# A change to a kernel

A Trainium2 kernel in raw Bass for eight cores. Each change is traced through the code before it is run; then its result is given, and at the end why.

## The reference

~~~python
import jax, jax.numpy as jnp
from jax import lax
import numpy as np
D_MODEL = 1024
BATCH = 4
SEQ = 4096
DEPTH = 2
PLE_DIM = 256
POOL_WINDOWS = (2, 4, 8, 16)
N_POOL_GROUPS = 4
POOL_WIDTH = D_MODEL
POOL_GROUP_DIM = POOL_WIDTH // N_POOL_GROUPS
SGU_WIDTH = D_MODEL
SGU_CHUNK = 128
SGU_GROUPS = 8
SGU_GROUP_DIM = SGU_WIDTH // SGU_GROUPS
N_BRANCH = 2
IN_WIDTH = POOL_WIDTH + 2 * SGU_WIDTH + N_BRANCH * D_MODEL
D_FF = 4 * D_MODEL
EPS = 1e-6
kernel_name = "hybrid_pool_sgu_gated_block"
def rmsnorm(x, g):
    xf = x.astype(jnp.float32)
    y = xf * lax.rsqrt(jnp.mean(xf * xf, axis=-1, keepdims=True) + EPS)
    return (y * g.astype(jnp.float32)).astype(x.dtype)
def layernorm(x, g, b):
    xf = x.astype(jnp.float32)
    mu = jnp.mean(xf, axis=-1, keepdims=True)
    xc = xf - mu
    y = xc * lax.rsqrt(jnp.mean(xc * xc, axis=-1, keepdims=True) + EPS)
    return (y * g.astype(jnp.float32) + b.astype(jnp.float32)).astype(x.dtype)
def pool_mixer(z, pool_w, pool_scale):
    B, S, _ = z.shape
    zf = z.astype(jnp.float32).reshape(B, S, N_POOL_GROUPS, POOL_GROUP_DIM)
    c = jnp.cumsum(zf, axis=1)
    t = jnp.arange(S)
    outs = []
    for gi, w in enumerate(POOL_WINDOWS):
        cg = c[:, :, gi]
        lagged = jnp.pad(cg, ((0, 0), (w, 0), (0, 0)))[:, :S]
        cnt = jnp.minimum(t + 1, w).astype(jnp.float32)[None, :, None]
        outs.append((cg - lagged) / cnt)
    pooled = (jnp.stack(outs, axis=2) - zf).astype(z.dtype)
    mixed = jnp.einsum('bsgc,gcd->bsgd', pooled, pool_w)
    return mixed.reshape(B, S, POOL_WIDTH) * pool_scale
def sgu_mixer(u, v, ln_g, ln_b, w_s, b_s):
    B, S, _ = v.shape
    n_chunks = S // SGU_CHUNK
    vn = layernorm(v, ln_g, ln_b).reshape(B, n_chunks, SGU_CHUNK, SGU_GROUPS, SGU_GROUP_DIM)
    causal = jnp.tril(jnp.ones((SGU_CHUNK, SGU_CHUNK), dtype=bool))
    ws = jnp.where(causal[None], w_s, jnp.zeros_like(w_s))
    mixed = jnp.einsum('hts,bcshd->bcthd', ws, vn) + b_s.T[None, None, :, :, None]
    return u * mixed.reshape(B, S, SGU_WIDTH)
def setup_inputs(seed: int = 0) -> dict:
    key = jax.random.key(seed)
    ks = jax.random.split(key, 24)
    def nrm(k, shape, scale):
        return jax.random.normal(k, shape, jnp.float32) * scale
    def gain(k, shape):
        return 1.0 + 0.05 * jax.random.normal(k, shape, jnp.float32)
    L, D = DEPTH, D_MODEL
    return {
        "x": nrm(ks[0], (BATCH, SEQ, D), 1.0),
        "p": nrm(ks[1], (DEPTH, BATCH, SEQ, PLE_DIM), 1.0),
        "pre_mix_g": gain(ks[2], (L, D)),
        "w_in": nrm(ks[3], (L, D, IN_WIDTH), D ** -0.5),
        "b_in": nrm(ks[4], (L, IN_WIDTH), 0.02),
        "pool_w": nrm(ks[5], (L, N_POOL_GROUPS, POOL_GROUP_DIM, POOL_GROUP_DIM), POOL_GROUP_DIM ** -0.5),
        "pool_scale": gain(ks[6], (L, POOL_WIDTH)),
        "sgu_ln_g": gain(ks[7], (L, SGU_WIDTH)),
        "sgu_ln_b": nrm(ks[8], (L, SGU_WIDTH), 0.02),
        "sgu_w_s": nrm(ks[9], (L, SGU_GROUPS, SGU_CHUNK, SGU_CHUNK), SGU_CHUNK ** -0.5),
        "sgu_b_s": 1.0 + 0.1 * jax.random.normal(ks[10], (L, SGU_GROUPS, SGU_CHUNK), jnp.float32),
        "w_pa": nrm(ks[11], (L, POOL_WIDTH, D), POOL_WIDTH ** -0.5),
        "w_pb": nrm(ks[12], (L, SGU_WIDTH, D), SGU_WIDTH ** -0.5),
        "w_o": nrm(ks[13], (L, D, D), D ** -0.5),
        "post_mix_g": gain(ks[14], (L, D)),
        "pre_ffn_g": gain(ks[15], (L, D)),
        "w_ff1": nrm(ks[16], (L, D, D_FF), D ** -0.5),
        "w_ff2": nrm(ks[17], (L, D_FF, D), D_FF ** -0.5),
        "post_ffn_g": gain(ks[18], (L, D)),
        "w_ple_gate": nrm(ks[19], (L, D, D), D ** -0.5),
        "w_ple_proj": nrm(ks[20], (L, PLE_DIM, D), PLE_DIM ** -0.5),
        "post_ple_g": gain(ks[21], (L, D)),
    }
def reference(x, p, pre_mix_g, w_in, b_in, pool_w, pool_scale, sgu_ln_g, sgu_ln_b, sgu_w_s,
              sgu_b_s, w_pa, w_pb, w_o, post_mix_g, pre_ffn_g, w_ff1, w_ff2, post_ffn_g,
              w_ple_gate, w_ple_proj, post_ple_g):
    B, S, D = x.shape
    for i in range(DEPTH):
        h = rmsnorm(x, pre_mix_g[i])
        proj = h @ w_in[i] + b_in[i]
        z = proj[..., :POOL_WIDTH]
        uv = jax.nn.gelu(proj[..., POOL_WIDTH:POOL_WIDTH + 2 * SGU_WIDTH])
        gates = jax.nn.sigmoid(proj[..., POOL_WIDTH + 2 * SGU_WIDTH:]).reshape(B, S, N_BRANCH, D)
        u, v = uv[..., :SGU_WIDTH], uv[..., SGU_WIDTH:]
        ya = pool_mixer(z, pool_w[i], pool_scale[i]) @ w_pa[i]
        yb = sgu_mixer(u, v, sgu_ln_g[i], sgu_ln_b[i], sgu_w_s[i], sgu_b_s[i]) @ w_pb[i]
        merged = gates[:, :, 0] * ya + gates[:, :, 1] * yb
        x = x + rmsnorm(merged @ w_o[i], post_mix_g[i])
        h = rmsnorm(x, pre_ffn_g[i])
        f = jnp.square(jax.nn.relu(h @ w_ff1[i])) @ w_ff2[i]
        x = x + rmsnorm(f, post_ffn_g[i])
        gate = jax.nn.sigmoid(x @ w_ple_gate[i])
        e = p[i] @ w_ple_proj[i]
        x = x + rmsnorm(gate * e, post_ple_g[i])
    return x
~~~

## The kernel

This version passes the check below. Parts that the changes do not touch are left out, as marked.

~~~python
import numpy as np
import concourse.bass as bass
import concourse.mybir as mybir
from contextlib import ExitStack
from concourse.bass_utils import run_bass_kernel_spmd
F32 = mybir.dt.float32
BF16 = mybir.dt.bfloat16
AF = mybir.ActivationFunctionType
ALU = mybir.AluOpType
D = 1024
L = 2
NCORES = 8
OWN = 2048
HALO = 128
NTOK = OWN + HALO
TT = 512
NTILE = 4
OWN0 = 32
COLS = OWN0 + TT
EPS = 1e-6
NBLK = 36
NCONST = L * 96 + 128 + 80
NWBUF = 4
BLK = 4096
SHORT_POOLW, SHORT_PROJ = 10, 34
V_PREMIX, V_POSTMIX, V_PREFFN, V_POSTFFN, V_POSTPLE, V_PSCALE, V_LNG, V_LNB = range(8)
POOL_WINDOWS = (2, 4, 8, 16)
SHORT_BLKS = (SHORT_POOLW, SHORT_PROJ)
SEM_NS = 90.0
TABLE_NS = 1300.0
HOLD_NS = 400.0
SWITCH_NS = 2500.0
ROUNDS = 8
NS_COL = 0.417
class Res:
    __slots__ = ("w", "rs", "const")
    def __init__(self, const=False):
        self.w = None
        self.rs = []
        self.const = const
class Op:
    __slots__ = ("i", "eng", "fns", "ns", "deps", "sem", "inc", "table", "nominal", "late", "tok", "users",
                 "left", "ready", "end", "due")
    def __init__(self, i, eng, fns, ns, deps, sem, inc, table, nominal, late):
        self.i, self.eng, self.fns, self.ns, self.deps = i, eng, fns, ns, deps
        self.sem, self.inc, self.table, self.nominal, self.late = sem, inc, table, nominal, late
        self.tok = None
        self.users = []
        self.left = 0
        self.ready = 0.0
        self.end = 0.0
        self.due = 0.0
class Prog:
    ENG = ("pe", "act", "dve", "pool", "sp")
    FREE = ("act", "dve")
    def __init__(self):
        self.ops = []
        self.semh = {}
        self.clock = 0.0
        self.spans = []
        self.q = {k: [] for k in self.ENG}
    def add_sem(self, key, handle):
        self.semh[key] = handle
    def _record(self, eng, fns, ns, reads, writes, sem, inc, table=None, late=0.0):
        deps = set()
        for r in reads:
# ... lines 67 to 83 left out
    def op(self, eng, ns, fn, reads=(), writes=(), table=None, late=0.0):
        return self._record(eng, [fn], ns, reads, writes, eng, 1, table, late)
    def group(self, fns, ns, reads=(), writes=()):
        return self._record("pe", fns, ns, reads, writes, "pe", 1)
    def dma(self, eng, sem, fn, ns, reads=(), writes=()):
        return self._record(eng, [fn], ns, reads, writes, sem, 16)
    def _links(self):
        for o in self.ops:
            o.users = []
        for o in self.ops:
            for d in o.deps:
                d.users.append(o)
# ... lines 96 to 187 left out
        def may(o):
            if o.table is None or o.table == table:
                return o.ready
            return max(o.ready, table_end + HOLD_NS)
# ... lines 192 to 248 left out
    def build(self, final_eng, final):
# ... lines 250 to 255 left out
        for k in self.ENG:
            seen = {}
            q = self.q[k]
            for o in order[k]:
                self._waits(k, o.deps, seen, q)
                q.extend(o.fns[:-1])
                s = self.semh[o.sem]
                q.append(lambda e, fn=o.fns[-1], s=s, n=o.inc: fn(e).then_inc(s, n))
            if k == final_eng:
                self._waits(k, final, seen, q)
    def _waits(self, k, deps, seen, q):
        need = {}
        for d in deps:
            key, val = d.tok
            if key == "pe" and k == "pe":
                continue
            if seen.get(key, 0) >= val:
                continue
            if need.get(key, 0) < val:
                need[key] = val
        for key, val in need.items():
            seen[key] = val
            s = self.semh[key]
            q.append(lambda e, s=s, val=val: e.wait_ge(s, val))
def R(n, const=False):
    return [Res(const) for _ in range(n)]
def act_ns(n, psum, ptrs=0):
    return (136.0 if psum else 190.0) + 0.833 * n + 93.0 * ptrs
def dve_ns(n, psum, rate=1.0):
    return (115.0 if psum else 185.0) + 1.042 * n / rate
def build_nc():
    nc = bass.Bass("TRN2", target_bir_lowering=False)
    xT = nc.dram_tensor("xT", [128, 8, NTOK], F32, kind="ExternalInput").ap()
    pT = nc.dram_tensor("pT", [L, 128, 2, NTOK], F32, kind="ExternalInput").ap()
    wst = nc.dram_tensor("wst", [L, NBLK, 128, BLK], F32, kind="ExternalInput").ap()
    cpack_d = nc.dram_tensor("cpack", [128, NCONST], F32, kind="ExternalInput").ap()
    bvrow_d = nc.dram_tensor("bvrow", [2, L * 1024], F32, kind="ExternalInput").ap()
    wsT_d = nc.dram_tensor("wsT", [128, L * 1024], F32, kind="ExternalInput").ap()
    bsbc_d = nc.dram_tensor("bsbc", [128, L * 1024], F32, kind="ExternalInput").ap()
    outT = nc.dram_tensor("outT", [128, 8, OWN], F32, kind="ExternalOutput").ap()
    P = Prog()
    with ExitStack() as es:
        def sb(name, shape, dt):
            return es.enter_context(nc.sbuf_tensor(name, shape, dt))
        WB = sb("WB", [128, NWBUF, BLK], BF16)
        BF = sb("BF", [128, 1024], F32)
        WSB = sb("WSB", [128, 1024], BF16)
        VB2 = sb("VB2", [2, L * 1024], BF16)
        CPACK = sb("CPACK", [128, NCONST], F32)
        CV = CPACK[:, 0:L * 64]
        BIN = CPACK[:, L * 64:L * 96]
        CM = CPACK[:, L * 96:L * 96 + 128]
        PC = CPACK[:, L * 96 + 128:NCONST]
        ONEB = sb("ONEB", [128, 128], BF16)
        ONEF = sb("ONEF", [128, 128], F32)
        EPSC = sb("EPSC", [128, 1], F32)
        EPSD = sb("EPSD", [128, 1], F32)
        TMP = sb("TMP", [128, 3, 528], F32)
        S1 = sb("S1", [128, COLS], F32)
        S2 = sb("S2", [128, COLS], F32)
        ZH = sb("ZH", [128, L, 8, 16], F32)
        T16 = sb("T16", [128, 16], F32)
        ST = sb("ST", [128, 2, 2, 6], F32)
        MVA = sb("MVA", [128, 2, 5, 2], F32)
        RSTD = sb("RSTD", [128, 2, 5], F32)
        NMR = sb("NMR", [128, 2, 5], F32)
        PS = es.enter_context(nc.psum_tensor("PS", [128, 8, 512], F32))
        for key in Prog.ENG + ("cst", "bv", "ws", "bs", "xh", "f0", "f1", "f2", "f3") + tuple("w%d" % i for i in range(NWBUF)):
            P.add_sem(key, es.enter_context(nc.semaphore("s_" + key)))
        rW, rPS, rTMP, rST = R(NWBUF), R(8), R(3), R(2)
        rBF, rWSB, rVB2, rS1, rS2, rT16 = (Res() for _ in range(6))
        rZH = [R(8) for _ in range(L)]
        rC, rOne = Res(), Res()
        rRSTD, rNMR = Res(), Res()
        class Stream:
            def __init__(self, s):
                self.s = s
                n = "AB"[s]
                self.xoff = 16 if s == 0 else 32
                self.X = sb("X" + n, [128, 8, COLS - self.xoff], F32)
                self.rX = R(8)
                self.off, self.U, self.rU, self.cb = [], [], [], []
                for i in range(7):
                    off = (0 if i in (0, 6) else 16) if s == 0 else 32
                    self.off.append(off)
                    self.rU.append(R(8))
                    self.cb.append((COLS - off) * 2)
                both = sb("U56" + n, [128, 8 * (2 * COLS - self.off[5] - self.off[6])], BF16)
                w5 = 8 * (COLS - self.off[5])
                for i in range(7):
                    if i == 5:
                        self.U.append(both[:, 0:w5])
                    elif i == 6:
                        self.U.append(both[:, w5:w5 + 8 * (COLS - self.off[6])])
                    else:
                        self.U.append(sb("U%d%s" % (i, n), [128, 8 * (COLS - self.off[i])], BF16)[:, :])
                self.RB = sb("RB" + n, [128, COLS - self.xoff], F32)
                self.rRB = Res()
# ... lines 354 to 358 left out
                for key in ("x", "o", "p", "e0", "e1"):
                    P.add_sem(key + n, es.enter_context(nc.semaphore("s_" + key + n)))
            def u(self, i, c, a, b):
                w = COLS - self.off[i]
                o = self.off[i]
                return self.U[i][:, c * w + a - o: c * w + b - o]
            def rr(self, i, b0, b1):
                cb = self.cb[i]
                return self.rU[i][b0 // cb: (b1 - 1) // cb + 1]
            def flat(self, i, b0, n, dt=F32):
                ap = self.U[i][:, b0 // 2: b0 // 2 + n * (2 if dt == F32 else 1)]
                return ap.bitcast(F32) if dt == F32 else ap
            def f(self, units, c, a, b, nch=1):
# ... lines 372 to 377 left out
                if nch == 1:
                    return ap[:, q, a - o: b - o], res
                return ap[:, q:q + nch, a - o: b - o], res
            def x(self, c, a, b):
                return self.X[:, c, a - self.xoff: b - self.xoff]
            def rb(self, a, b):
                return self.RB[:, a - self.xoff: b - self.xoff]
        SA, SB = Stream(0), Stream(1)
# ... lines 386 to 388 left out
        STREAMS = (SA, SB)
        psn = [0]
        def banks(n):
            b = psn[0]
            if b + n > 8:
                b = 0
            psn[0] = (b + n) % 8
            return list(range(b, b + n))
        tmn = [0]
        def tmp():
            t = tmn[0]
            tmn[0] = (t + 1) % 3
            return t
        def blocks(a, b):
            n = b - a
            if n <= 512:
                return [(a, n)]
            h = n // 2
            return [(a, h), (a + h, h)]
        def ps(bks, cbl):
            w = cbl[0][1]
            if len(bks) == 1:
                return PS[:, bks[0], 0:w]
            return PS[:, bks[0]:bks[0] + 2, 0:w]
        def sv(ap, cbl):
            return ap if len(cbl) == 1 else ap.rearrange("p (b w) -> p b w", b=2)
        stream = [(l, j) for _ in range(NTILE // 2) for l in range(L) for j in range(NBLK)]
        wstate = {"issued": 0, "cons": 0}
        def w_issue(behind=()):
            i = wstate["issued"]
            if i >= len(stream):
                return
            l, j = stream[i]
            b = i % NWBUF
            n = 2048 if j in SHORT_BLKS else BLK
            P.dma("pool", "w%d" % b,
                  lambda e: e.dma_start(out=WB[:, b, 0:n], in_=wst[l, j, :, 0:n]), 1.6 * n, reads=list(behind), writes=[rW[b]])
            wstate["issued"] += 1
        def w_take(n):
            i = wstate["cons"]
            wstate["cons"] += n
            return [(i + j) % NWBUF for j in range(n)]
        def cv(l, vi, c):
            col = (l * 8 + vi) * 8 + c
            return CV[:, col:col + 1]
        P.dma("sp", "cst", lambda e: e.dma_start(out=CPACK[:], in_=cpack_d), 700.0, writes=[rC])
        P.op("dve", 100.0, lambda e: e.memset(ONEB[:], 1.0), writes=[rOne])
        P.op("dve", 100.0, lambda e: e.memset(ONEF[:], 1.0), writes=[rOne])
        P.op("dve", 100.0, lambda e: e.memset(EPSC[:], EPS), writes=[rOne])
        P.op("act", 200.0, lambda e: e.activation(out=EPSD[:], in_=EPSC[:], func=AF.Ln), reads=[rOne], writes=[Res()], table="ln")
        rC.const = rOne.const = True
        XH = SA.flat(5, 0, 1024).rearrange("p (c t) -> p c t", c=8)
        rXH = SA.rr(5, 0, 4096)
        HH = SA.flat(2, 4224, 1024, BF16).rearrange("p (c t) -> p c t", c=8)
        rHH = SA.rr(2, 4224, 6272)
        SQH = SA.flat(3, 2112, 1024, BF16).rearrange("p (c t) -> p c t", c=8)
        rSQH = SA.rr(3, 2112, 4160)
        RBH = SA.flat(3, 4224, 128)
        rRBH = SA.rr(3, 4224, 4736)
        NTH = SA.flat(1, 4224, 1024, BF16)
        rNTH = SA.rr(1, 4224, 6272)
        VTH = SA.flat(4, 4224, 1024)
        rVTH = SA.rr(4, 4224, 8320)
        def load_x(S, t):
            a = OWN0 if t else 16
            c0 = HALO + t * TT - (OWN0 - a)
            n = COLS - a
            P.dma("sp", "xA" if S.s == 0 else "xB", lambda e: e.dma_start(
                out=S.X[:, :, a - S.xoff: COLS - S.xoff], in_=xT[:, :, c0:c0 + n]), 12000.0, writes=S.rX)
        def load_first():
            for d in range(4):
# ... lines 460 to 467 left out
        def load_x_early(S, t):
            c0 = HALO + t * TT
            for h in range(2):
                i = 5 + h
                o = S.off[i]
                ap = S.U[i][:, :].bitcast(F32).rearrange("p (c t) -> p c t", c=4)
                P.dma("sp", "e%d" % h + "AB"[S.s], lambda e, h=h, ap=ap, o=o: e.dma_start(
                    out=ap[:, :, OWN0 - o: COLS - o], in_=xT[:, 4 * h:4 * h + 4, c0:c0 + TT]), 6000.0, writes=S.rU[i])
# ... lines 476 to 514 left out
        def tail_ones(sq, rsq, cbl):
            bks = banks(len(cbl))
            for dc in range(8):
                fns = [lambda e, bk=bk, dc=dc, c0=c0, w=w: e.matmul(
                    PS[:, bk, 0:w], ONEB[:], sq(dc, c0, c0 + w), start=(dc == 0), stop=(dc == 7))
                    for bk, (c0, w) in zip(bks, cbl)]
                P.group(fns, sum(w for _, w in cbl) * NS_COL, reads=[rOne] + rsq(dc), writes=[rPS[bk] for bk in bks])
            return bks
        def rsqrt_of(dst, rdst, bks, cbl):
            n = sum(w for _, w in cbl)
            P.op("act", act_ns(n, True, 1), lambda e: e.activation(
                out=sv(dst, cbl), in_=ps(bks, cbl), func=AF.Ln, bias=EPSC[:, 0:1], scale=1.0 / D),
                reads=[rPS[bk] for bk in bks] + [rOne], writes=[rdst], table="ln")
            P.op("act", act_ns(n, False), lambda e: e.activation(out=dst, in_=dst, func=AF.Exp, scale=-0.5),
                 reads=[rdst], writes=[rdst], table="ln")
        class Pass:
            def __init__(self, S, st, l):
                self.S, self.l = S, l
                self.t = 2 * st + S.s
# ... lines 534 to 541 left out
            def sq(self, dc, a, b):
                return self.S.u(1, dc, a, b)
            def rsq(self, dc):
                return [self.S.rU[1][dc]]
            def xin(self, dc, a, b):
                if self.early:
                    return self.S.f((5, 6), dc, a, b)
                return self.S.x(dc, a, b), [self.S.rX[dc]]
            def premix_squares(self):
                a, b = (16, COLS) if self.halo else (OWN0, COLS)
                for dc in range(8):
                    xi, rx = self.xin(dc, a, b)
                    P.op("act", act_ns(b - a, False), lambda e, dc=dc, xi=xi: e.activation(
                        out=self.sq(dc, a, b), in_=xi, func=AF.Square), reads=rx, writes=self.rsq(dc))
# ... lines 556 to 566 left out
            def halo_norm(self):
# ... lines 568 to 581 left out
                P.op("dve", dve_ns(128, False), lambda e: e.tensor_copy(out=h3[:, :, 0:16], in_=HH[:, :, 96:112]),
                     reads=rHH, writes=S.rU[0])
            def fm(self, b, rhs, rrhs, nk, evac, cbl=None, fis=range(4), kstride=512, kouter=False, perk=False,
                   after=None):
                cbl = cbl or self.cbs
                n = sum(w for _, w in cbl)
                fis = list(fis)
                def mm(bk, k, fi, c0, w):
                    return lambda e: e.matmul(PS[:, bk, 0:w], WB[:, b, k * kstride + fi * 128: k * kstride + (fi + 1) * 128],
                                              rhs(k, c0, c0 + w), start=(k == 0), stop=(k == nk - 1))
                if kouter:
                    per = 4 // len(cbl)
                    for s0 in range(0, len(fis), per):
                        sub = fis[s0:s0 + per]
                        bkm = {fi: banks(len(cbl)) for fi in sub}
                        allb = [rPS[bk] for fi in sub for bk in bkm[fi]]
                        for k in range(nk):
                            fns = [mm(bkm[fi][ci], k, fi, c0, w) for fi in sub for ci, (c0, w) in enumerate(cbl)]
                            P.group(fns, n * len(sub) * NS_COL, reads=[rW[b]] + rrhs(k), writes=allb)
                            if k % 2 and k < nk - 1:
                                yield
                        for fi in sub:
                            evac(fi, bkm[fi])
                        yield
                    return
                for idx, fi in enumerate(fis):
                    bks = banks(len(cbl))
                    wr = [rPS[bk] for bk in bks]
                    step = 1 if (perk and idx == 0) else 8
                    for k0 in range(0, nk, step):
                        ks = range(k0, k0 + step)
                        fns = [mm(bks[ci], k, fi, c0, w) for k in ks for ci, (c0, w) in enumerate(cbl)]
                        P.group(fns, n * step * NS_COL, reads=[rW[b]] + [r for k in ks for r in rrhs(k)], writes=wr)
                        if k0 + step < nk and (k0 + step) % 8 == 0:
                            yield
                    evac(fi, bks)
                    if after is not None:
                        after(fi)
                    yield
            def h(self, k, a, b):
                return self.S.u(0, k, a, b)
            def rh(self, k):
                return [self.S.rU[0][k]]
            def z_half(self, b, half):
                S = self.S
                def evac(fi, bks):
                    slot = S.zn % S.zslots
                    S.zn += 1
                    w = COLS - S.zoff
                    b0 = slot * w * 4
                    self.pool_chunk(half * 4 + fi, S.flat(6, b0, w), S.rr(6, b0, b0 + w * 4), bks)
                yield from self.fm(b, self.h, self.rh, 8, evac, cbl=self.zcbs)
                w_done(S)
# ... lines 635 to 675 left out
            def vt(self, c):
                S = self.S
                i, b0 = (5, c * 4096) if c < 2 else (6, (c - 2) * 4096)
                return S.flat(i, b0, 1024), S.rr(i, b0, b0 + 4096)
            def chunks(self):
                return ([-1] if (self.halo and self.l == 0) else []) + [0, 1, 2, 3]
            def v_stage(self, bs):
                S, l = self.S, self.l
                for c in self.chunks():
# ... lines 685 to 714 left out
            def v_normed(self):
                S = self.S
                for c in self.chunks():
# ... lines 718 to 722 left out
                    P.op("act", act_ns(1024, False, 2), lambda e, c=c, src=src, dst=dst: e.activation(
                        out=dst, in_=src, func=AF.Identity, scale=S.RSTD[:, c + 1:c + 2], bias=S.NMR[:, c + 1:c + 2]),
                        reads=rs + [rRSTD, rNMR], writes=rd)
            def in_half(self, b, unit, func, table, bcol, half, after=None):
                S, l = self.S, self.l
                x0, x1 = self.r
                def evac(fi, bks):
                    fc = half * 4 + fi
                    col = l * 32 + bcol + fc
                    P.op("act", act_ns(self.n, True, 1), lambda e: e.activation(
                        out=sv(S.u(unit, fc, x0, x1), self.cbs), in_=ps(bks, self.cbs), func=func,
                        bias=BIN[:, col:col + 1]), reads=[rPS[bk] for bk in bks] + [rC], writes=[S.rU[unit][fc]],
                        table=table)
                yield from self.fm(b, self.h, self.rh, 8, evac, kouter=(unit == 3 and half == 0), after=after)
                w_done(S)
            def u_half(self, b, half):
                return self.in_half(b, 3, AF.Gelu_apprx_tanh, "gelu", 8, half)
            def ga_half(self, b, half):
                return self.in_half(b, 4, AF.Sigmoid, "sigmoid", 16, half)
            def gb_half(self, b, half):
                return self.in_half(b, 5, AF.Sigmoid, "sigmoid", 24, half,
                                    after=lambda fi: self.sgu_head(half * 4 + fi))
            def sgu_gate(self, h, src, rs, a, b):
                S, l = self.S, self.l
                tb = tmp()
                n = b - a
                bf = BF[:, h * 128:(h + 1) * 128]
                if n == 512:
                    out = TMP[:, tb, 0:n].rearrange("p (a t) -> p a t", a=4)
                    in0 = src.rearrange("p (a t) -> p a t", a=4)
                    in1 = bf.unsqueeze(1).broadcast_to([128, 4, 128])
                else:
                    out, in0, in1 = TMP[:, tb, 0:n], src, bf[:, 128 - n:128]
                P.op("dve", dve_ns(n, True), lambda e: e.scalar_tensor_tensor(
                    out=out, in0=in0, scalar=cv(l, V_LNG, h), in1=in1, op0=ALU.mult, op1=ALU.add),
                    reads=rs + [rC, rBF], writes=[rTMP[tb]])
                P.op("dve", dve_ns(n, False), lambda e: e.tensor_tensor(
                    out=S.u(3, h, a, b), in0=TMP[:, tb, 0:n], in1=S.u(3, h, a, b), op=ALU.mult),
                    reads=[rTMP[tb], S.rU[3][h]], writes=[S.rU[3][h]])
            def sgu_halo(self):
                bk = banks(1)[0]
                fns = [lambda e, h=h: e.matmul(
                    PS[:, bk, h * 16:(h + 1) * 16], NTH[:, h * 128:(h + 1) * 128],
                    WSB[:, h * 128 + 112:(h + 1) * 128], start=True, stop=True) for h in range(8)]
                P.group(fns, 600.0, reads=rNTH + [rWSB], writes=[rPS[bk]])
                for h in range(8):
                    self.sgu_gate(h, PS[:, bk, h * 16:(h + 1) * 16], [rPS[bk]], 16, 32)
            def sgu_head(self, h):
                S = self.S
                bk = banks(1)[0]
                fns = [lambda e, c=c: e.matmul(
                    PS[:, bk, c * 128:(c + 1) * 128], S.flat(2, c * 2048 + h * 256, 128, BF16),
                    WSB[:, h * 128:(h + 1) * 128], start=True, stop=True) for c in range(4)]
                P.group(fns, 512 * NS_COL, reads=S.rU[2] + [rWSB], writes=[rPS[bk]])
                self.sgu_gate(h, PS[:, bk, 0:512], [rPS[bk]], OWN0, COLS)
            def pm_stage(self, b4):
                S, l = self.S, self.l
                a, b = self.r
                for gi in range(8):
                    g, dh = gi // 2, gi % 2
                    bks = banks(len(self.cbs))
                    fns = []
                    for cc in range(2):
                        for bk, (c0, w) in zip(bks, self.cbs):
                            o0 = (g * 2 + cc) * 256 + dh * 128
                            fns.append(lambda e, bk=bk, o0=o0, g=g, cc=cc, c0=c0, w=w: e.matmul(
                                PS[:, bk, 0:w], WB[:, b4, o0:o0 + 128], S.u(1, 2 * g + cc, c0, c0 + w),
                                start=(cc == 0), stop=(cc == 1)))
                    P.group(fns, 2 * self.n * NS_COL, reads=[rW[b4], S.rU[1][2 * g], S.rU[1][2 * g + 1]],
                            writes=[rPS[bk] for bk in bks])
                    rp = [rPS[bk] for bk in bks]
                    out = sv(S.u(0, gi, a, b), self.cbs)
                    if gi % 2 == 0:
                        P.op("dve", dve_ns(self.n, True), lambda e, bks=bks, gi=gi, out=out: e.tensor_scalar(
                            out=out, in0=ps(bks, self.cbs), scalar1=cv(l, V_PSCALE, gi), scalar2=None, op0=ALU.mult),
                            reads=rp + [rC], writes=[S.rU[0][gi]])
                    else:
                        P.op("act", act_ns(self.n, True, 1), lambda e, bks=bks, gi=gi, out=out: e.activation(
                            out=out, in_=ps(bks, self.cbs), func=AF.Identity, scale=cv(l, V_PSCALE, gi)),
                            reads=rp + [rC], writes=[S.rU[0][gi]])
                    if gi % 4 == 3:
                        yield
                w_done(S)
            def pa_half(self, blk, half):
                S = self.S
                a, b = self.r
                def evac(fi, bks):
                    oc = half * 4 + fi
                    ga = sv(S.u(4, oc, a, b), self.cbs)
                    P.op("dve", dve_ns(self.n, True), lambda e: e.tensor_tensor(
                        out=ga, in0=ps(bks, self.cbs), in1=ga, op=ALU.mult),
                        reads=[rPS[bk] for bk in bks] + [S.rU[4][oc]], writes=[S.rU[4][oc]])
                yield from self.fm(blk, self.h, self.rh, 8, evac, perk=(half == 0))
                w_done(S)
            def pb_half(self, blk, half):
                S = self.S
                a, b = self.r
                def evac(fi, bks):
                    oc = half * 4 + fi
                    gb = S.u(5, oc, a, b)
                    P.op("dve", dve_ns(self.n, True), lambda e: e.tensor_tensor(
                        out=sv(gb, self.cbs), in0=ps(bks, self.cbs), in1=sv(gb, self.cbs), op=ALU.mult),
                        reads=[rPS[bk] for bk in bks] + [S.rU[5][oc]], writes=[S.rU[5][oc]])
                    P.op("dve", dve_ns(self.n, False, 2), lambda e: e.tensor_tensor(
                        out=gb, in0=gb, in1=S.u(4, oc, a, b), op=ALU.add),
                        reads=[S.rU[5][oc], S.rU[4][oc]], writes=[S.rU[5][oc]])
                yield from self.fm(blk, lambda k, c0, c1: S.u(3, k, c0, c1), lambda k: [S.rU[3][k]], 8, evac,
                                   perk=(half == 0))
                w_done(S)
            def evac_O(self, units, oc, bks, vi):
                S, l = self.S, self.l
                a, b = self.r
                rp = [rPS[bk] for bk in bks]
                o, ro = S.f(units, oc, a, b)
                P.op("act", act_ns(self.n, True), lambda e: e.activation(
                    out=sv(self.sq(oc, a, b), self.cbs), in_=ps(bks, self.cbs), func=AF.Square),
                    reads=rp, writes=self.rsq(oc) + rp)
                if oc % 2:
                    P.op("act", act_ns(self.n, True, 1), lambda e: e.activation(
                        out=sv(o, self.cbs), in_=ps(bks, self.cbs), func=AF.Identity, scale=cv(l, vi, oc)),
                        reads=rp + [rC], writes=ro)
                else:
                    P.op("dve", dve_ns(self.n, True), lambda e: e.tensor_scalar(
                        out=sv(o, self.cbs), in0=ps(bks, self.cbs), scalar1=cv(l, vi, oc), scalar2=None, op0=ALU.mult),
                        reads=rp + [rC], writes=ro)
            def o_half(self, blk, half):
                S = self.S
                yield from self.fm(blk, lambda k, c0, c1: S.u(5, k, c0, c1), lambda k: [S.rU[5][k]], 8,
                                   lambda fi, bks: self.evac_O((2, 3), half * 4 + fi, bks, V_POSTMIX),
                                   kouter=(half == 0))
                w_done(S)
            def norm(self):
                S = self.S
                a, b = self.r
                bks = tail_ones(self.sq, self.rsq, self.cbs)
                rsqrt_of(S.rb(a, b), S.rRB, bks, self.cbs)
# ... lines 859 to 886 left out
            def post_mix(self):
                self.norm()
                self.residual((2, 3), hunit=0, hvi=V_PREFFN)
            def acts(self, k):
                return 2 + k // 8, k % 8
            def ff1_block(self, blk, j):
                S = self.S
                a, b = self.r
                def evac(fi, bks):
                    u, c = self.acts(j * 4 + fi)
                    tb = tmp()
                    t = TMP[:, tb, 0:self.n]
                    rp = [rPS[bk] for bk in bks]
                    P.op("act", act_ns(self.n, True), lambda e: e.activation(
                        out=sv(t, self.cbs), in_=ps(bks, self.cbs), func=AF.Relu), reads=rp, writes=[rTMP[tb]])
                    P.op("dve", dve_ns(self.n, True), lambda e: e.tensor_tensor(
                        out=sv(S.u(u, c, a, b), self.cbs), in0=ps(bks, self.cbs), in1=sv(t, self.cbs), op=ALU.mult),
                        reads=rp + [rTMP[tb]], writes=[S.rU[u][c]])
                yield from self.fm(blk, self.h, self.rh, 8, evac, kouter=(j == 0))
                w_done(S)
            def ffn_eps(self):
                S = self.S
                a, b = self.r
                for dc in range(8):
                    P.op("act", act_ns(self.n, False), lambda e, dc=dc: e.activation(
                        out=self.sq(dc, a, b), in_=S.x(dc, a, b), func=AF.Square), reads=[S.rX[dc]], writes=self.rsq(dc))
            def ffn_eps2(self):
                S = self.S
# ... lines 915 to 923 left out
            def ff2_block(self, blk, j):
                S = self.S
                def rhs(k, c0, c1):
                    u, c = self.acts(k)
                    return S.u(u, c, c0, c1)
                def rrhs(k):
                    u, c = self.acts(k)
                    return [S.rU[u][c]]
                yield from self.fm(blk, rhs, rrhs, 32, lambda fi, bks: self.evac_O((6, 0), j, bks, V_POSTFFN),
                                   fis=[0], kstride=128)
                w_done(S)
            def post_ffn(self):
                S = self.S
# ... lines 937 to 946 left out
            def load_p(self):
                S = self.S
                a, b = self.r
                c0 = HALO + self.t * TT - (OWN0 - a)
                P.dma("pool", "pA" if S.s == 0 else "pB", lambda e: e.dma_start(
                    out=S.PB[:, :, 0:self.n], in_=pT[self.l, :, :, c0:c0 + self.n]), 1500.0, writes=[S.rPB])
            def ple_stage(self, bs):
                S = self.S
                a, b = self.r
                bp = bs[1]
                for half in range(2):
                    gate = {}
                    def evac(fi, bks, half=half, gate=gate):
                        tb = tmp()
                        gate[fi] = tb
                        t = TMP[:, tb, 0:self.n]
                        P.op("act", act_ns(self.n, True), lambda e: e.activation(
                            out=sv(t, self.cbs), in_=ps(bks, self.cbs), func=AF.Sigmoid),
                            reads=[rPS[bk] for bk in bks], writes=[rTMP[tb]], table="sigmoid")
# ... lines 966 to 989 left out
            def ple_first(self, blk, evac, after):
                S = self.S
                pend = []
                def ev(fi, bks):
                    pend.append((fi, bks))
                for _ in self.fm(blk, lambda k, c0, c1: S.u(2, k, c0, c1), lambda k: [S.rU[2][k]], 8, ev, kouter=True):
                    while pend:
                        fi, bks = pend.pop(0)
                        evac(fi, bks)
                        after(fi)
                    yield
            def post_ple(self):
                self.norm()
                self.residual((3, 4), vi=V_POSTPLE)
                if self.last:
                    S = self.S
                    t = self.t
                    for dc in range(8):
                        stores.append(P.dma("sp", "oA" if S.s == 0 else "oB", lambda e, dc=dc: e.dma_start(
                            out=outT[:, dc, t * TT:(t + 1) * TT], in_=S.x(dc, OWN0, COLS)), 1500.0, reads=[S.rX[dc]]))
        stores = []
        def w_done(S, n=1):
            if S.s == 1:
                for _ in range(n):
                    w_issue()
        def run(gens, inserts=()):
            ins = sorted(inserts, key=lambda x: x[0])
            i = 0
            for gen in gens:
                for _ in gen:
                    while ins and ins[0][0] <= i:
                        ins.pop(0)[1]()
                    i += 1
            for _, fn in ins:
                fn()
        def v_norm():
            P.op("act", 300.0, lambda e: e.activation(
                out=RSTD[:], in_=MVA[:, :, :, 1], func=AF.Ln, bias=EPSC[:, 0:1], scale=1.0),
                reads=SA.rMV + SB.rMV + [rOne], writes=[rRSTD], table="ln")
            P.op("act", 210.0, lambda e: e.activation(out=RSTD[:], in_=RSTD[:], func=AF.Exp, scale=-0.5),
                 reads=[rRSTD], writes=[rRSTD], table="ln")
            P.op("dve", 100.0, lambda e: e.scalar_tensor_tensor(
                out=NMR[:], in0=MVA[:, :, :, 0], scalar=-1.0, in1=RSTD[:], op0=ALU.mult, op1=ALU.mult),
                reads=SA.rMV + SB.rMV + [rRSTD], writes=[rNMR])
        P.op("dve", 60.0, lambda e: e.memset(MVA[:], 1.0), writes=SA.rMV + SB.rMV)
        load_first()
        first = Pass(SA, 0, 0)
        first.premix_squares()
        first.premix_norm()
        first.halo_norm()
        bias_setup()
        sgu_setup(0, SA, 2, 0)
        prev = None
        for st in range(NTILE // 2):
            for l in range(L):
                A, B = Pass(SA, st, l), Pass(SB, st, l)
                nxt = (st, 1) if l == 0 else ((st + 1, 0) if st + 1 < NTILE // 2 else None)
                def both(n, gens, ia=(), ib=()):
                    bs = w_take(n)
                    run(gens(A, bs), ia)
                    run(gens(B, bs), ib)
                ia = []
                if prev is not None:
                    ia.append((0, prev.post_ple))
                ia += [(4 if prev is None else 0, B.premix_squares), (6 if prev is None else 9, B.premix_norm),
                       (10, lambda: sgu_setup2(l))]
                both(3, lambda T, w: [T.u_half(w[0], 0), T.u_half(w[1], 1), T.z_half(w[2], 0)], ia)
                if prev is not None and prev.last:
                    load_x(SB, B.t)
                bs = w_take(3)
                run([A.v_stage(bs), A.ga_half(bs[2], 0)])
                run([B.v_stage(bs)])
                v_norm()
                A.v_normed()
                B.v_normed()
                run([B.ga_half(bs[2], 0)])
                if st == 0 and l == 0:
                    A.sgu_halo()
                both(3, lambda T, w: [T.z_half(w[0], 1), T.ga_half(w[1], 1), T.gb_half(w[2], 0)])
                both(3, lambda T, w: [T.gb_half(w[0], 1), T.pm_stage(w[1]), T.pa_half(w[2], 0)])
                both(2, lambda T, w: [T.pa_half(w[0], 1), T.pb_half(w[1], 0)])
                both(3, lambda T, w: [T.pb_half(w[0], 1), T.o_half(w[1], 0), T.o_half(w[2], 1)],
                     (), [(0, A.post_mix)])
                both(3, lambda T, w: [T.ff1_block(w[j], j) for j in range(3)],
                     [(0, B.post_mix), (4, A.ffn_eps), (11, A.ffn_eps2)], [(4, B.ffn_eps)])
                A.load_p()
                B.load_p()
                both(3, lambda T, w: [T.ff1_block(w[j], 3 + j) for j in range(3)], [(1, B.ffn_eps2)])
                both(2, lambda T, w: [T.ff1_block(w[j], 6 + j) for j in range(2)])
                both(2, lambda T, w: [T.ff2_block(w[j], j) for j in range(2)])
                both(3, lambda T, w: [T.ff2_block(w[j], 2 + j) for j in range(3)])
                both(3, lambda T, w: [T.ff2_block(w[j], 5 + j) for j in range(3)], (), [(0, A.post_ffn)])
                bs = w_take(3)
                if nxt is not None and A.last:
                    load_x_early(SA, 2 * nxt[0])
                run([A.ple_stage(bs)], [(0, B.post_ffn)])
                if nxt is not None:
                    sgu_setup(nxt[1], SA, 2, 0)
                if nxt is not None and B.last:
                    load_x_early(SB, 2 * nxt[0] + 1)
                ins = [(0, A.post_ple)]
                if nxt is not None:
                    NA = Pass(SA, *nxt)
                    ins += [(0, NA.premix_squares), (7, NA.premix_norm)]
                run([B.ple_stage(bs)], ins)
                if nxt is not None and A.last:
                    load_x(SA, 2 * nxt[0])
                prev = B
        prev.post_ple()
        P.build("sp", stores)
        with nc.Block() as block:
            @block.tensor
            def _(e):
                for f in P.q["pe"]:
                    f(e)
            @block.scalar
            def _(e):
                for f in P.q["act"]:
                    f(e)
            @block.vector
            def _(e):
                for f in P.q["dve"]:
                    f(e)
            @block.gpsimd
            def _(e):
                for f in P.q["pool"]:
                    f(e)
            @block.sync
            def _(e):
                for f in P.q["sp"]:
                    f(e)
    return nc
def _fm8(v):
    return np.ascontiguousarray(v.reshape(8, 128).T)
def _blk_k512(W, col0):
    K = W.shape[0]
    return W[:, col0:col0 + 512].reshape(K // 128, 128, 512).transpose(1, 0, 2).reshape(128, -1)
def _build_wstream(inp):
    ws = np.zeros((L, NBLK, 128, BLK), np.float32)
    for l in range(L):
        w_in = inp["w_in"][l]
        order = [1024, 1536, 0, 2048, 2560, 3072, 512, 3584, 4096, 4608]
        for j, c0 in enumerate(order):
            ws[l, j] = _blk_k512(w_in, c0)
        ws[l, SHORT_POOLW, :, :2048] = inp["pool_w"][l].reshape(4, 2, 128, 256).transpose(2, 0, 1, 3).reshape(128, 2048)
        for i, name in enumerate(("w_pa", "w_pb", "w_o")):
            for half in range(2):
                ws[l, 11 + 2 * i + half] = _blk_k512(inp[name][l], half * 512)
        for j in range(8):
            ws[l, 17 + j] = _blk_k512(inp["w_ff1"][l], j * 512)
        w2 = inp["w_ff2"][l]
        for j in range(8):
            ws[l, 25 + j] = w2[:, j * 128:(j + 1) * 128].reshape(32, 128, 128).transpose(1, 0, 2).reshape(128, BLK)
        for half in range(2):
            ws[l, 33 + 2 * half] = _blk_k512(inp["w_ple_gate"][l], half * 512)
        ws[l, SHORT_PROJ, :, :2048] = inp["w_ple_proj"][l].reshape(2, 128, 1024).transpose(1, 0, 2).reshape(128, 2048)
    return ws
_NC_CACHE = {}
def make_in_maps(inp):
    x, p = inp["x"], inp["p"]
    B, S, _ = x.shape
    wst = _build_wstream(inp)
    cvec = np.zeros((128, L * 64), np.float32)
    names = ["pre_mix_g", "post_mix_g", "pre_ffn_g", "post_ffn_g", "post_ple_g", "pool_scale", "sgu_ln_g", "sgu_ln_b"]
    for l in range(L):
        for vi, nm in enumerate(names):
            cvec[:, (l * 8 + vi) * 8:(l * 8 + vi + 1) * 8] = _fm8(inp[nm][l])
    binfm = np.zeros((128, L * 32), np.float32)
    bvrow = np.zeros((2, L * 1024), np.float32)
    for l in range(L):
        b = inp["b_in"][l]
        for gi, c0 in enumerate((0, 1024, 3072, 4096)):
            binfm[:, l * 32 + gi * 8: l * 32 + (gi + 1) * 8] = _fm8(b[c0:c0 + 1024])
        bvrow[:, l * 1024:(l + 1) * 1024] = b[2048:3072]
    wsT = np.ascontiguousarray(inp["sgu_w_s"].transpose(3, 0, 1, 2)).reshape(128, L * 1024)
    bsbc = np.ascontiguousarray(np.broadcast_to(inp["sgu_b_s"].reshape(1, L * 1024), (128, L * 1024)))
    si = np.arange(128)
    cmask = (si[:, None] <= si[None, :]).astype(np.float32)
    in_maps = []
    for c in range(NCORES):
        b, half = c // 2, c % 2
# ... lines 1171 to 1190 left out
def kernel(**inputs):
    inp = {k: np.asarray(v, dtype=np.float32) for k, v in inputs.items()}
    B, S, _ = inp["x"].shape
# ... lines 1194 to 1200 left out
        b, half = c // 2, c % 2
# ... lines 1202 to 1205 left out
~~~

## The check

Each version is built for the chip and then run in the instruction-level simulator with its race detector on. The run must end, and the outputs must be finite and agree with the reference within bounds. A version can fail by a data race, a semaphore race, a deadlock, NaN or inf, wrong values, a read of memory that it has not written, or a refusal by the build. The simulator fills memory that was never written with NaN and refuses most reads of bytes that still belong to an earlier tile.

## Change 1, to the kernel above

~~~diff
--- before.py
+++ after.py
@@ -293,6 +293,7 @@
     wsT_d = nc.dram_tensor("wsT", [128, L * 1024], F32, kind="ExternalInput").ap()
     bsbc_d = nc.dram_tensor("bsbc", [128, L * 1024], F32, kind="ExternalInput").ap()
     outT = nc.dram_tensor("outT", [128, 8, OWN], F32, kind="ExternalOutput").ap()
+    wfold = nc.dram_tensor("wfold", [L, 2, 128, BLK], BF16, kind="Internal").ap()
     P = Prog()
     with ExitStack() as es:
         def sb(name, shape, dt):
@@ -320,7 +321,7 @@
         RSTD = sb("RSTD", [128, 2, 5], F32)
         NMR = sb("NMR", [128, 2, 5], F32)
         PS = es.enter_context(nc.psum_tensor("PS", [128, 8, 512], F32))
-        for key in Prog.ENG + ("cst", "bv", "ws", "bs", "xh", "f0", "f1", "f2", "f3") + tuple("w%d" % i for i in range(NWBUF)):
+        for key in Prog.ENG + ("cst", "fo00", "fo01", "fo10", "fo11", "bv", "ws", "bs", "xh", "f0", "f1", "f2", "f3") + tuple("w%d" % i for i in range(NWBUF)):
             P.add_sem(key, es.enter_context(nc.semaphore("s_" + key)))
         rW, rPS, rTMP, rST = R(NWBUF), R(8), R(3), R(2)
         rBF, rWSB, rVB2, rS1, rS2, rT16 = (Res() for _ in range(6))
@@ -412,15 +413,24 @@
             return PS[:, bks[0]:bks[0] + 2, 0:w]
         def sv(ap, cbl):
             return ap if len(cbl) == 1 else ap.rearrange("p (b w) -> p b w", b=2)
-        stream = [(l, j) for _ in range(NTILE // 2) for l in range(L) for j in range(NBLK)]
+        stream = [(st, l, j) for st in range(NTILE // 2) for l in range(L) for j in range(NBLK)
+                  if st == 0 or j != SHORT_POOLW]
+        rFD = [R(2) for _ in range(L)]
+        rFB = [R(4), R(4)]
         wstate = {"issued": 0, "cons": 0}
         def w_issue(behind=()):
             i = wstate["issued"]
             if i >= len(stream):
                 return
-            l, j = stream[i]
+            st, l, j = stream[i]
             b = i % NWBUF
             n = 2048 if j in SHORT_BLKS else BLK
+            if st > 0 and j in (SHORT_POOLW + 1, SHORT_POOLW + 2):
+                h = j - SHORT_POOLW - 1
+                P.dma("pool", "w%d" % b, lambda e: e.dma_start(out=WB[:, b, :], in_=wfold[l, h]), 0.9 * n,
+                      reads=list(behind) + [rFD[l][h]], writes=[rW[b]])
+                wstate["issued"] += 1
+                return
             P.dma("pool", "w%d" % b,
                   lambda e: e.dma_start(out=WB[:, b, 0:n], in_=wst[l, j, :, 0:n]), 1.6 * n, reads=list(behind), writes=[rW[b]])
             wstate["issued"] += 1
@@ -775,34 +785,6 @@
                     WSB[:, h * 128:(h + 1) * 128], start=True, stop=True) for c in range(4)]
                 P.group(fns, 512 * NS_COL, reads=S.rU[2] + [rWSB], writes=[rPS[bk]])
                 self.sgu_gate(h, PS[:, bk, 0:512], [rPS[bk]], OWN0, COLS)
-            def pm_stage(self, b4):
-                S, l = self.S, self.l
-                a, b = self.r
-                for gi in range(8):
-                    g, dh = gi // 2, gi % 2
-                    bks = banks(len(self.cbs))
-                    fns = []
-                    for cc in range(2):
-                        for bk, (c0, w) in zip(bks, self.cbs):
-                            o0 = (g * 2 + cc) * 256 + dh * 128
-                            fns.append(lambda e, bk=bk, o0=o0, g=g, cc=cc, c0=c0, w=w: e.matmul(
-                                PS[:, bk, 0:w], WB[:, b4, o0:o0 + 128], S.u(1, 2 * g + cc, c0, c0 + w),
-                                start=(cc == 0), stop=(cc == 1)))
-                    P.group(fns, 2 * self.n * NS_COL, reads=[rW[b4], S.rU[1][2 * g], S.rU[1][2 * g + 1]],
-                            writes=[rPS[bk] for bk in bks])
-                    rp = [rPS[bk] for bk in bks]
-                    out = sv(S.u(0, gi, a, b), self.cbs)
-                    if gi % 2 == 0:
-                        P.op("dve", dve_ns(self.n, True), lambda e, bks=bks, gi=gi, out=out: e.tensor_scalar(
-                            out=out, in0=ps(bks, self.cbs), scalar1=cv(l, V_PSCALE, gi), scalar2=None, op0=ALU.mult),
-                            reads=rp + [rC], writes=[S.rU[0][gi]])
-                    else:
-                        P.op("act", act_ns(self.n, True, 1), lambda e, bks=bks, gi=gi, out=out: e.activation(
-                            out=out, in_=ps(bks, self.cbs), func=AF.Identity, scale=cv(l, V_PSCALE, gi)),
-                            reads=rp + [rC], writes=[S.rU[0][gi]])
-                    if gi % 4 == 3:
-                        yield
-                w_done(S)
             def pa_half(self, blk, half):
                 S = self.S
                 a, b = self.r
@@ -812,7 +794,8 @@
                     P.op("dve", dve_ns(self.n, True), lambda e: e.tensor_tensor(
                         out=ga, in0=ps(bks, self.cbs), in1=ga, op=ALU.mult),
                         reads=[rPS[bk] for bk in bks] + [S.rU[4][oc]], writes=[S.rU[4][oc]])
-                yield from self.fm(blk, self.h, self.rh, 8, evac, perk=(half == 0))
+                yield from self.fm(blk, lambda k, c0, c1: S.u(1, k, c0, c1),
+                                   lambda k: [S.rU[1][k], rFB[half][k // 2]], 8, evac, perk=(half == 0))
                 w_done(S)
             def pb_half(self, blk, half):
                 S = self.S
@@ -1022,6 +1005,33 @@
                     i += 1
             for _, fn in ins:
                 fn()
+        def fold(l, bp, bs):
+            for i in range(8):
+                w = WB[:, bp, i * 256:(i + 1) * 256]
+                P.op("dve", dve_ns(256, False, 2), lambda e, w=w, i=i: e.tensor_scalar(
+                    out=w, in0=w, scalar1=cv(l, V_PSCALE, i), scalar2=None, op0=ALU.mult),
+                    reads=[rW[bp], rC], writes=[rW[bp]])
+            for half in range(2):
+                b = bs[half]
+                for g in range(4):
+                    bk = banks(2) if psn[0] < 7 else banks(2)
+                    for cc in range(2):
+                        fns = [lambda e, dc=dc, cc=cc, g=g, b=b, bk=bk: e.matmul(
+                            PS[:, bk[cc], :], WB[:, bp, (g * 2 + dc) * 256 + cc * 128:(g * 2 + dc) * 256 + cc * 128 + 128],
+                            WB[:, b, (g * 2 + dc) * 512:(g * 2 + dc + 1) * 512], start=(dc == 0), stop=(dc == 1))
+                            for dc in range(2)]
+                        P.group(fns, 2 * 512 * NS_COL, reads=[rW[bp], rW[b], rFB[half][g]], writes=[rPS[bk[cc]]])
+                    for cc in range(2):
+                        k = g * 2 + cc
+                        out = WB[:, b, k * 512:(k + 1) * 512]
+                        if cc:
+                            P.op("act", act_ns(512, True), lambda e, out=out, bk=bk: e.activation(
+                                out=out, in_=PS[:, bk[1], :], func=AF.Copy), reads=[rPS[bk[1]]], writes=[rFB[half][g]])
+                        else:
+                            P.op("dve", dve_ns(512, True), lambda e, out=out, bk=bk: e.tensor_copy(
+                                out=out, in_=PS[:, bk[0], :]), reads=[rPS[bk[0]]], writes=[rFB[half][g]])
+                P.dma("sp", "fo%d%d" % (l, half), lambda e, half=half, b=b: e.dma_start(out=wfold[l, half], in_=WB[:, b, :]), 4000.0,
+                      reads=rFB[half] + [rW[b]], writes=[rFD[l][half]])
         def v_norm():
             P.op("act", 300.0, lambda e: e.activation(
                 out=RSTD[:], in_=MVA[:, :, :, 1], func=AF.Ln, bias=EPSC[:, 0:1], scale=1.0),
@@ -1066,8 +1076,21 @@
                 if st == 0 and l == 0:
                     A.sgu_halo()
                 both(3, lambda T, w: [T.z_half(w[0], 1), T.ga_half(w[1], 1), T.gb_half(w[2], 0)])
-                both(3, lambda T, w: [T.gb_half(w[0], 1), T.pm_stage(w[1]), T.pa_half(w[2], 0)])
-                both(2, lambda T, w: [T.pa_half(w[0], 1), T.pb_half(w[1], 0)])
+                if st == 0:
+                    bs = w_take(4)
+                    run([A.gb_half(bs[0], 1)])
+                    fold(l, bs[1], bs[2:])
+                    w_done(B.S)
+                    run([B.gb_half(bs[0], 1)])
+                    bs = bs[2:]
+                else:
+                    bs = w_take(1)
+                    run([A.gb_half(bs[0], 1)])
+                    run([B.gb_half(bs[0], 1)])
+                    bs = w_take(2)
+                run([A.pa_half(bs[0], 0), A.pa_half(bs[1], 1)])
+                run([B.pa_half(bs[0], 0), B.pa_half(bs[1], 1)])
+                both(1, lambda T, w: [T.pb_half(w[0], 0)])
                 both(3, lambda T, w: [T.pb_half(w[0], 1), T.o_half(w[1], 0), T.o_half(w[2], 1)],
                      (), [(0, A.post_mix)])
                 both(3, lambda T, w: [T.ff1_block(w[j], j) for j in range(3)],
@@ -1131,7 +1154,7 @@
         order = [1024, 1536, 0, 2048, 2560, 3072, 512, 3584, 4096, 4608]
         for j, c0 in enumerate(order):
             ws[l, j] = _blk_k512(w_in, c0)
-        ws[l, SHORT_POOLW, :, :2048] = inp["pool_w"][l].reshape(4, 2, 128, 256).transpose(2, 0, 1, 3).reshape(128, 2048)
+        ws[l, SHORT_POOLW, :, :2048] = inp["pool_w"][l].transpose(0, 2, 1).reshape(4, 2, 128, 256).transpose(2, 0, 1, 3).reshape(128, 2048)
         for i, name in enumerate(("w_pa", "w_pb", "w_o")):
             for half in range(2):
                 ws[l, 11 + 2 * i + half] = _blk_k512(inp[name][l], half * 512)
~~~

### Trace

1. The diff, hunk by hunk.
   - `wfold`: an Internal DRAM tensor, bf16, [2, 2, 128, 4096].
   - Four semaphores `fo00` to `fo11`.
   - `stream` becomes (st, l, j) and drops `SHORT_POOLW` for st 1. `rFD` (2 x 2) and `rFB` (2 x 4) are new. `w_issue` loads j = 11, 12 from `wfold` when st > 0.
   - `pm_stage` is removed with its PSUM evacuations into unit 0.
   - `pa_half` takes its rhs from unit 1 and also reads `rFB[half][k // 2]`.
   - `fold` is added: it scales the pool weights in place, multiplies them into the pa blocks, writes back into `WB`, and stores to `wfold`.
   - The main loop has a new take/run order, with `w_take(4)` and a lone `w_done(B.S)` for st 0.
   - The host transposes `pool_w`.

2. Algebra of the fold. Is the contraction right? The target is W'[c, n] = sum over d of pool_w[g][c, d] * scale[d] * w_pa[256g + d, n]. The host array after `transpose(0, 2, 1)` is [g, d, c]. The reshape gives [g, dc, 128, c], which lands at column (g*2+dc)*256 + c with d on partitions.
   - The scale for slice i = g*2+dc is `cv(l, V_PSCALE, i)`, whose rows are features 128i to 128i+127, which agrees.
   - lhsT is [d, 128 of c] and rhs is `WB[:, b, (g*2+dc)*512...]`, rows 256g + 128dc. The output has c on partitions and 512 columns, written to k = g*2+cc. `pa_half` then multiplies chunk k of `WB` with unit 1 chunk k, the pooled values `pm_stage` used to read. For g = 0, g = 2 and g = 3 the k values are 0/1, 4/5, 6/7. The arithmetic holds.

3. In-place overwrite. Can an evacuation destroy rows that the other cc still reads? Both PE groups are recorded before either evacuation and carry `rFB[half][g]` as a read. Each evacuation carries `writes=[rFB[half][g]]`, so it waits for both groups. The DVE and ACT evacuations are chained by the same resource. The g slices are disjoint. Closed.

4. PSUM. Each matmul writes 512 fp32, one 2 KiB bank, which is the limit the Trainium skill's PSUM page gives. `banks(2) if psn[0] < 7 else banks(2)` is the same call twice. At `psn[0]` = 7, `b + n` = 9 restarts at 0. Each bank has its own start/stop pair and `rPS` tracking. Evacuations write bf16 to SBUF, not to PSUM. Closed.

5. The DRAM round trip. The store runs on `sp`, bf16 to bf16, so no cast is asked of HWDGE. It reads `rFB[half]` and `rW[b]` and writes `rFD[l][half]`. The st 1 load reads `rFD[l][h]`, so it waits for `fo` at 16. The "DMA: Bandwidth & Descriptors" page of the Trainium skill says only the full count shows the data landed, and each `fo` semaphore is incremented by one DMA only. `rFD` is written in st 0, and the first st 1 load of block 11 is recorded much later. Closed.

6. Slot reuse after a fold. The evacuations write `WB[b]` under `rFB` only, not `rW[b]`. Could the next load into the slot overtake them? That load waits for all readers of `rW[b]`: the fold groups, the store and the `pa_half` groups. The last two also depend on `rFB`, hence on the evacuations. Closed.

7. Ring accounting in st 0, l 0. `i % NWBUF` gives slots 0 to 3, and only stream B releases (`if S.s == 1`). The initial issue sits in left-out lines (`load_first` or nearby). A four-slot ring holds at most 4 unread blocks, and `w_take(4)` needs 4, so the working count is 4.
   - Blocks 0 to 2 are taken, then 3 to 5, then 6 to 8. Nine releases follow (those of `v_stage` are left out), so issued = 13. Blocks 9, 10, 11, 12 are in slots 1, 2, 3, 0.
   - `w_take(4)` returns [1, 2, 3, 0]: gb half 1, pool weights, pa 0, pa 1.

8. The releases after that take. `run([A.gb_half(bs[0], 1)])` reads slot 1, and its `w_done(S)` does nothing because s = 0. `fold(l, bs[1], bs[2:])` reads slots 2, 3, 0. Then comes `w_done(B.S)`, which calls `w_issue()` with i = 13. The slot is 13 % 4 = 1. Is slot 1 free? The intended release is the pool block in slot 2, but the ring always replaces the oldest block, and that is block 9.
   - `run([B.gb_half(bs[0], 1)])` follows and reads slot 1. It has not been recorded yet when the DMA of block 13 is.
   - The DMA waits only for earlier users of `rW[1]`, which include A's groups. B's groups then depend on this DMA as the latest writer.
   - Block 13 is `ws[l, 11 + 2*1 + 0]`, `w_pb` columns 0 to 511.
   So B's `gb_half` half 1 computes sigmoid(h @ w_pb[:, 0:512] + b) where h @ w_in[:, 4608:5120] is needed.

9. Does the old code share this order? There, `both(3, ...)` ran all of A and then all of B, and each B stage released after its own reads: after B's gb, block 13 went to slot 1; after B's pm, block 14 went to slot 2. In st 0 the number of releases is unchanged, but one now precedes the last read of the oldest block.

10. Could the hidden initial count rescue it? With 3 issued at first, block 12 would not be in slot 0 when `fold` reads it. Slot 0 would still hold block 8, and `w_done(B.S)` would then load unfolded `w_pa` over the result. That is wrong too. With more than 4, unread blocks would be overwritten earlier. No count helps.

11. Is it a race or a hang instead? Block 13's DMA waits for A's PE reads, and B's matmuls wait for semaphore `w1`. All accesses are ordered. B's later `pb_half(w[0], 0)` takes index 13, slot 1, and finds its proper block. B's gb release issues 14 into slot 2, whose fold readers are recorded. No wait cycle appears. The values are finite, since the weights have a similar scale.

12. Size of the error. For tile B of st 0, in both layers, 512 of 1024 features have gates unrelated to the true ones. l = 1 has the same phase: index 45 is slot 1, and i = 49 goes to slot 1. The gates multiply yb, and the merged value is normalised and added to x. Two more sublayers read x. This is an error of order tenths on 512 tokens per core, not bf16 rounding.

13. st 1: `w_take(1)`, then `w_take(2)`, with no lone release. Each release follows B's reads, so this branch closes.

14. Weighing. The fold algebra, the in-place writes and the DRAM round trip close. The early `w_done(B.S)` is certain on every schedule, because it is fixed in record order. It is fully ordered by semaphores, so the detector has nothing to report. The forecast is finite but wrong outputs.

Verdict before the run: it gives wrong values (chance of passing: 4 in 100).

### Result

The version gave wrong values.

~~~text
output 0 (4, 4096, 1024): relative error 1.055e-01 (under 2e-2 is asked for); farthest at (0, 2809, 1020): -2.6221771240234375 for -6.049809455871582
~~~

## Trying a fix

Step 8 found it: the lone `w_done(B.S)` loads block 13 over block 9 before `B.gb_half(bs[0], 1)` reads slot 1. The message's farthest point fits: batch 0, token 2809 is local token 761 of the second half, tile 1, stream B at st 0. The release must follow that read.

~~~diff
--- before.py
+++ after.py
@@ -1081,6 +1081,6 @@
                     run([A.gb_half(bs[0], 1)])
                     fold(l, bs[1], bs[2:])
+                    run([B.gb_half(bs[0], 1)])
                     w_done(B.S)
-                    run([B.gb_half(bs[0], 1)])
                     bs = bs[2:]
                 else:
~~~

B's gate stage now reads block 9 and itself releases slot 1 for block 13; the lone call then releases slot 2, whose pool block only `fold` reads, for block 14. The totals of takes and releases do not change, and blocks 11 and 12 stay until B's `pa_half` stages. The remaining risk is a smaller error that the first one hid, in the fold's bf16 products or the round trip through `wfold`; the algebra closes, so a pass is likely. Chance of passing: 91 in 100.

The patched version passed the check.

The pass confirms that the order of the last read and the release was the fault. It tests the fold, the in-place writes and the `wfold` round trip only together, and the patched version was not run on a chip. The patch cures the fault and keeps the whole change. It gives up only the refill ahead of stream B's gate stage, which was the fault itself. No other printed place needs mending.

## Why change 1 failed

The rule is in the code: `w_issue` fills slot `i % NWBUF` with the next block, so a release frees the oldest block, whichever stage calls it. The replaced kernel was protected because each printed stage released its block after stream B's reads, in the order of the stream. A chip would be harmed too, since the wrong order is in the program itself; not run.

The trace in hindsight. The forecast was right. Step 8 decided it, step 9 showed that the older order released after B's reads, and step 11 explained why no race or hang came first.

Steps 7 and 10 rested on a left-out initial issue and on the releases in `v_stage`. Steps 3, 5, 6, 8 and 11 rested on the partly left-out `_record` for their dependences. The pass of the patched version settles the doubt about the prefetch: with three blocks issued at first, `fold` would read block 8 in slot 0 there too. The failing result alone does not, since step 10 forecasts wrong values for every count. The patched version keeps the fold arithmetic, the in-place overwrite and the `wfold` round trip, so the pass supports steps 2 to 6 in the simulator. The trace named no second fault, and the pass shows none. The 512 tokens per core of step 12 are slightly too few: the longest window in `POOL_WINDOWS` is 16, so in layer 1 the first 15 tokens of tile 2 also pool over wrong values from tile 1.

To carry over. When a change adds or moves a release of a ring that always refills its oldest slot, or moves a read of that ring, compute the slot of the next issue and check that every stream's last read of the block now in that slot is recorded before it. Full ordering by semaphores does not show that the right block is read.
